# A change to a kernel

A Trainium2 kernel in raw Bass. Each change is traced through the code before it is run; then its result is given, and at the end why.

## The inputs

From the reference program:

~~~python
D_MODEL = 1024
BATCH = 1
SEQ = 1024
DEPTH = 2
CHUNK = 64
HEAD_DIM = 64
A_Q_HEADS = 8
A_KV_HEADS = 2
A_WINDOW = 128
A_WINDOW_CHUNKS = A_WINDOW // CHUNK
B_HEADS = 8
SB_BLOCK = 128
C_HEADS = 16
C_LEFT_CHUNKS = 8
C_REL_CLIP = 256
C_REL_SIZE = (CHUNK - 1) + C_REL_CLIP + 1
T5_BUCKETS = 32
T5_MAX_DIST = 128
N_GROUPS = 4
EXPERTS_PER_GROUP = 8
N_EXPERTS = N_GROUPS * EXPERTS_PER_GROUP
D_EXPERT = 512
MOE_TOP_K = 2
MOE_BLOCK = 128
DEEPNORM_ALPHA = (2 * DEPTH) ** 0.25
DEEPNORM_BETA = (8 * DEPTH) ** -0.25
LN_EPS = 1e-5
NEG_INF = -1e30
N_EVEN = (DEPTH + 1) // 2
N_ODD = DEPTH // 2
A_Q_W = A_Q_HEADS * HEAD_DIM
A_KV_W = A_KV_HEADS * HEAD_DIM
B_W = B_HEADS * HEAD_DIM
AB_SPLIT_SIZES = (A_Q_W, A_KV_W, A_KV_W, B_W, B_W, B_W)
AB_IN = sum(AB_SPLIT_SIZES)
AB_OUT = A_Q_W + B_W
C_W = C_HEADS * HEAD_DIM
kernel_name = "hybrid_swa_stickbreak_chunkattn_hmoe"
_drawn_inputs = setup_inputs
def setup_inputs(seed: int = 0) -> dict:
    key = jax.random.key(seed)
    ks = jax.random.split(key, 18)
    f32 = jnp.float32
    nrm = lambda k, shape, sc: jax.random.normal(k, shape, f32) * sc
    return {
        "x": nrm(ks[0], (BATCH, SEQ, D_MODEL), 1.0),
        "ab_w_in": nrm(ks[1], (N_EVEN, D_MODEL, AB_IN), D_MODEL ** -0.5),
        "ab_w_out": nrm(ks[2], (N_EVEN, AB_OUT, D_MODEL), AB_OUT ** -0.5 * DEEPNORM_BETA),
        "ab_sinks": nrm(ks[3], (N_EVEN, A_Q_HEADS), 0.5),
        "t5_bias": nrm(ks[4], (T5_BUCKETS, A_Q_HEADS), 0.5),
        "c_w_in": nrm(ks[5], (N_ODD, D_MODEL, 3 * C_W), D_MODEL ** -0.5),
        "c_w_out": nrm(ks[6], (N_ODD, C_W, D_MODEL), C_W ** -0.5 * DEEPNORM_BETA),
        "c_rel_bias": nrm(ks[7], (N_ODD, C_HEADS, C_REL_SIZE), 0.5),
        "ln_gain": 1.0 + nrm(ks[8], (DEPTH, 2, D_MODEL), 0.02),
        "ln_bias": nrm(ks[9], (DEPTH, 2, D_MODEL), 0.02),
        "moe_w_group": nrm(ks[10], (DEPTH, D_MODEL, N_GROUPS), D_MODEL ** -0.5),
        "moe_b_group": nrm(ks[11], (DEPTH, N_GROUPS), 0.01),
        "moe_w_router": nrm(ks[12], (DEPTH, N_GROUPS, D_MODEL, EXPERTS_PER_GROUP), D_MODEL ** -0.5),
        "moe_b_router": nrm(ks[13], (DEPTH, N_GROUPS, EXPERTS_PER_GROUP), 0.01),
        "moe_w_gate": nrm(ks[14], (DEPTH, N_EXPERTS, D_MODEL, D_EXPERT), D_MODEL ** -0.5),
        "moe_w_up": nrm(ks[15], (DEPTH, N_EXPERTS, D_MODEL, D_EXPERT), D_MODEL ** -0.5),
        "moe_w_down": nrm(ks[16], (DEPTH, N_EXPERTS, D_EXPERT, D_MODEL), D_EXPERT ** -0.5 * DEEPNORM_BETA),
    }
def setup_inputs(seed=0):
    import zlib
    import numpy as np
    out = dict(_drawn_inputs(seed))
    spreads = {}
    factors = {'ab_sinks': 25.416,
     'c_rel_bias': 2.957,
     'moe_b_group': 17.033,
     'moe_b_router': 7.258,
     't5_bias': 2.956}
    for name, (base, spread) in spreads.items():
        noise = np.random.default_rng([zlib.crc32(name.encode()), seed]).standard_normal(out[name].shape)
        drawn = base * np.exp(spread * noise) if base else spread * noise
        out[name] = jnp.asarray(drawn.astype(out[name].dtype))
    for name, factor in factors.items():
        out[name] = (out[name] * factor).astype(out[name].dtype)
    return out
~~~

## The kernel

This version passes the check below. Parts that the changes do not touch are left out, as marked.

~~~python
import math
from contextlib import ExitStack
import numpy as np
import concourse.bass as bass
import concourse.mybir as mybir
F32 = mybir.dt.float32
F32R = mybir.dt.float32r
BF16 = mybir.dt.bfloat16
I32 = mybir.dt.int32
ALU = mybir.AluOpType
ACT = mybir.ActivationFunctionType
AX = mybir.AxisListType
P = 128
SEQ = 1024
D = 1024
TILES = SEQ // P
CH = D // P
DH = 64
BANK = 512
CHUNK = 64
ALPHA = 4 ** 0.25
LN_EPS = 1e-5
NEG = -1e30
GROUPS, PER_GROUP = 4, 8
EXPERTS = GROUPS * PER_GROUP
FF = 512
FCH = FF // P
PAIRS = 2 * SEQ
EXTRA = PAIRS // P - 1
# ... lines 30 to 32 left out
SLOT_W = 4096
KB = 256
AT_X_HI, AT_X_LO, AT_ROWS, AT_WORK = 0, 32, 64, 96
AT_GATE = 185
# ... lines 37 to 59 left out
class Layer:
    def __init__(self, pairs, first, fills):
# ... lines 62 to 72 left out
        halves = [(i, g) for g in range(2) for i in first]
# ... lines 74 to 91 left out
        count = 0
# ... lines 93 to 102 left out
    def at(self, s):
# ... lines 104 to 108 left out
    def before(self, n):
# ... lines 110 to 131 left out
class Chain:
    def __init__(self, eng, sem, base=0):
        self.eng, self.sem, self.base, self.n = eng, sem, base, 0
    def link(self, ins):
        self.n += 1
        ins.then_inc(self.sem, 1)
        self.eng.wait_ge(self.sem, self.base + self.n)
def build(nc, x, ab_w_in, ab_w_out, ab_sinks, t5_bias, c_w_in, c_w_out, c_rel_bias, ln_gain, ln_bias,
          moe_w_group, moe_b_group, moe_w_router, moe_b_router, moe_w_gate, moe_w_up, moe_w_down, out):
    ctx = ExitStack()
    with ctx:
# ... lines 143 to 172 left out
        def place(kb, elements, dt=F32):
            names[0] += 1
            assert kb * 1024 + elements * (2 if dt == BF16 else 4) <= ARENA_KB * 1024
            return nc.alloc_sbuf_tensor_at(f"arena_{names[0]}", [P, elements], dt, offset=arena0 + int(kb * 1024))[:]
# ... lines 177 to 188 left out
        phase_sems = []
        def sems(*names):
            made = [nc.alloc_semaphore(n) for n in names]
            phase_sems.extend(made)
            return made
        def lasting_sems(*names):
            return [ctx.enter_context(nc.semaphore(n)) for n in names]
        def prime(pool, made):
            for m in made:
                pool.sem_inc(m, 1)
# ... lines 199 to 204 left out
        lines_a_out, lines_c_out, passed = lasting_sems("lines_a_out", "lines_c_out", "passed")
# ... lines 206 to 208 left out
        raw_in_of = [lasting_sems(*[f"raw_{m}_{layer}" for m in range(3)]) for layer in range(2)]
# ... lines 210 to 222 left out
        out_in = lasting_sems(*[f"out_in{c}" for c in range(CH)])
# ... lines 224 to 238 left out
        def split_lo(eng, tile, src, high):
            return eng.tensor_tensor(tile, src, high.bitcast(F32), ALU.subtract)
# ... lines 241 to 244 left out
        class Load:
            def __init__(self):
# ... lines 247 to 249 left out
                x_in = sems(*[f"x_in{t}" for t in range(TILES)])
# ... lines 251 to 337 left out
                def tensor(pe, project):
# ... lines 339 to 357 left out
                    pe.wait_ge(lo_kept, 2 * TILES)
                self.half_ready = lambda pe: pe.wait_ge(lo_kept, TILES)
                self.sync, self.gpsimd, self.scalar, self.vector, self.tensor = sync, gpsimd, scalar, vector, tensor
        def attention(layer, lead):
# ... lines 362 to 367 left out
            WK = AT_WORK
            w_hi = [place(WK + 89 + 8 * b, CH * P, F32R) for b in range(2)] + [place(WK + 16, CH * P, F32R)]
            w_lo = [place(WK + 93 + 8 * b, CH * P, F32R) for b in range(2)] + [place(WK + 24, CH * P, F32R)]
# ... lines 371 to 416 left out
            raw_in = raw_in_of[layer]
            B_TURN, B_PROJ, B_OUT = 4, 6, 7
            def need(eng, sem, n):
                if n > 0:
                    eng.wait_ge(sem, n)
# ... lines 422 to 440 left out
            def _(sp):
# ... lines 442 to 454 left out
                for n in range(len(plan.pairs)):
                    for at, i in enumerate(plan.fills[n]):
                        sp.wait_ge(lo_ready, i if plan.slot[i - 1] == plan.slot[i] else 1)
# ... lines 458 to 464 left out
            def _(pe):
                def project(i, g, part):
                    steps = ((w_hi[w_slot(i)], x_hi), (w_hi[w_slot(i)], x_lo), (w_lo[w_slot(i)], x_hi))
                    for a in range(12 * part, 12 * part + 12):
                        k, c = a // CH, a % CH
                        if a == 0:
                            need(pe, proj_kept, plan.nth[i, g] - (1 if i < plan.first else 0))
                            pe.wait_ge(hi_ready, i + 1)
                            if i == 0 and g == 0:
                                lead.half_ready(pe)
                        if k == 2 and c == 0:
                            pe.wait_ge(lo_ready, i + 1)
# ... lines 477 to 481 left out
                def scores(s):
# ... lines 483 to 490 left out
                    for a, w in places[0][1]:
                        for k, (qs, ks) in enumerate(((q_hi, k_hi), (q_lo, k_hi), (q_hi, k_lo))):
                            for h in range(2):
                                own = slice(DH * h, DH * (h + 1))
                                at = places[h][0] + a
# ... lines 496 to 555 left out
            def keep_turned(eng, copy, s, h, what):
# ... lines 557 to 560 left out
                copy(probs_t[s % 2][h][:, a:b], bank(B_TURN + h)[:, 0:b - a]).then_inc(t_copied[h], 1)
            def free_for(eng, i):
# ... lines 563 to 567 left out
                elif job.m == K and plan.before(n) is not None:
                    for h in range(2):
                        eng.wait_ge(s_ready[h], TILES * (plan.before(n) + 1))
            @block.scalar
            def _(act):
                def split_w(i):
                    act.wait_ge(raw_in[plan.slot[i]], plan.landed[i])
                    if i >= plan.first:
                        act.wait_ge(proj_done, plan.nth[i - 2, 1] + 1)
                    act.copy(w_hi[w_slot(i)], w_raw[plan.slot[i]]).then_inc(hi_ready, 1)
                def keep_half(i, g):
                    job = plan.jobs[i]
                    b, kv = job.pair.n % 2, job.pair.kv
                    cols = half_cols(g)
# ... lines 582 to 584 left out
                    if job.m == Q:
                        act.mul(q_hi[b][:, cols], job_bank(i, g), DH ** -0.5).then_inc(hi_kept, 1)
                    elif job.m == K:
                        act.copy(k_hi[kv][:, cols], job_bank(i, g)).then_inc(hi_kept, 1)
                    if g == 1 and plan.first <= i + 2 < len(plan.jobs):
                        split_w(i + 2)
                def keep_values(s, h):
                    pair, _ = plan.at(s)
                    act.wait_ge(t_ready[h], plan.group[s]["values"] + 1)
                    if plan.before(pair.n) is not None:
                        act.wait_ge(o_ready, TILES * (plan.before(pair.n) + 1))
                    act.copy(v_r[pair.kv][:, half_cols(h)], bank(B_TURN + h)).then_inc(t_copied[h], 1)
# ... lines 597 to 613 left out
                def begin(s):
                    for h in range(2):
                        if plan.at(s)[0].soft:
# ... lines 617 to 623 left out
                for s in range(plan.steps):
                    pair, t = plan.at(s)
# ... lines 626 to 629 left out
                    for h in range(2):
                        keep_turned(act, act.copy, s, h, "low")
# ... lines 632 to 634 left out
                    if high(pair, t) and not pair.soft:
                        for h in range(2):
                            keep_turned(act, act.copy, s, h, "high")
# ... lines 638 to 640 left out
            def _(dve):
                chain = Chain(dve, dve_seq)
                def split_w(i):
                    dve.wait_ge(hi_ready, i + 1)
                    split_lo(dve, w_lo[w_slot(i)], w_raw[plan.slot[i]], w_hi[w_slot(i)]).then_inc(lo_ready, 1)
                def keep_half(i, g):
                    job = plan.jobs[i]
                    b, kv = job.pair.n % 2, job.pair.kv
                    cols = half_cols(g)
# ... lines 650 to 653 left out
                    if job.m == Q:
                        dve.scalar_tensor_tensor(out=q_lo[b][:, cols], in0=job_bank(i, g), scalar=DH ** -0.5,
                                                 in1=q_hi[b][:, cols].bitcast(F32), op0=ALU.mult, op1=ALU.subtract
                                                 ).then_inc(proj_kept, 1)
                    elif job.m == K:
                        split_lo(dve, k_lo[kv][:, cols], job_bank(i, g), k_hi[kv][:, cols]).then_inc(proj_kept, 1)
                    else:
                        old = [n for m, n in plan.index if m == V and n < job.pair.n]
                        if old:
                            for h in range(2):
                                dve.wait_ge(t_ready[h], plan.group[TILES * max(old)]["values"] + 1)
                        dve.tensor_copy(v_t[:, cols], job_bank(i, g)).then_inc(proj_kept, 1)
                    if g == 1 and plan.first <= i + 2 < len(plan.jobs):
                        split_w(i + 2)
                def lower(s, h):
                    pair, t = plan.at(s)
# ... lines 670 to 685 left out
                def scale(s):
                    pair, t = plan.at(s)
                    for h in range(2):
                        dve.wait_ge(e_ready[h], s + 1)
                        ins = dve.reciprocal(recip[s % 2][h], rowsum[s % 2][h])
                    chain.link(ins)
# ... lines 692 to 694 left out
                def product(s, h):
                    pair, t = plan.at(s)
# ... lines 697 to 707 left out
                def keep_y(s):
                    pair, t = plan.at(s)
                    dve.wait_ge(o_ready, s + 1)
                    dve.tensor_copy(y_of(layer, pair.n)[:, half_cols(t // 4)], bank(B_OUT)).then_inc(y_kept, 1)
                def begin(s):
                    for h in range(2):
                        if plan.at(s)[0].soft:
# ... lines 715 to 724 left out
                if plan.at(0)[0].soft:
                    scale(0)
                for s in range(plan.steps):
                    pair, t = plan.at(s)
# ... lines 729 to 732 left out
                    if s + 1 < plan.steps and plan.at(s + 1)[0].soft:
# ... lines 734 to 743 left out
            def _(pool):
                lead.gpsimd(pool)
                chain = Chain(pool, pool_seq)
                for n in range(n_soft):
                    pool.wait_ge(bias_in[n % 2], 32 * (n // 2 + 1))
                    first = CHUNK if n_a else 0
                    for h in range(2):
# ... lines 751 to 753 left out
                        ins = pool.memset(bias[n % 2][h][CHUNK:P, width - first - CHUNK:width], NEG)
                    ins.then_inc(bias_ready, 1)
                if has_b:
                    pool.wait_ge(lo_ready, 3)
# ... lines 758 to 764 left out
                    for h in range(2):
                        ins = pool.memset(left[h][:, SEQ:SEQ + 1], 1.0)
                    ins.then_inc(consts_ready, 1)
                    pool.wait_ge(consts_ready, 1)
                    for s in range(soft_steps, plan.steps):
                        pair, t = plan.at(s)
# ... lines 771 to 802 left out
        AT_W_HI, AT_W_LO = AT_WORK + 12, AT_WORK + 44
        class MixerOut:
            def __init__(self, layer, moe):
                self.layer, self.moe = layer, moe
                n = f"_m{layer}"
                w_hi = place(AT_W_HI, CH * D, F32R).rearrange("p (c n) -> p c n", c=CH)
                w_lo = place(AT_W_LO, CH * D, F32R).rearrange("p (c n) -> p c n", c=CH)
                x_t = place(AT_WORK, D)
                gain_bias = place(AT_WORK + 4, 2 * D).rearrange("p (k n) -> p k n", k=2)
                (x_in, par_in, gain_in, yh_kept, yl_kept, wh_ready, wl_ready, mix_ready, added, var_ready, root_ready,
                 normed, x_turned, x_kept, x1_out, log_ready, log_kept, chain_sem, chosen_sent, rank_ready, ones_sent,
                 list_done, slots_ready, exp_sent, exp_done, count_done, extra_sent, extra_done, extras_ready) = sems(
                     *[s + n for s in (
                         "x_in", "par_in", "gain_in", "yh_kept", "yl_kept", "wh_ready", "wl_ready", "mix_ready", "added",
                         "var_ready", "root_ready", "normed", "x_turned", "x_kept", "x1_out", "log_ready",
                         "log_kept", "chain", "chosen_sent", "rank_ready", "ones_sent", "list_done", "slots_ready",
                         "exp_sent", "exp_done", "count_done", "extra_sent", "extra_done", "extras_ready")])
                self.x1_out, self.slots_ready, self.extras_ready = x1_out, slots_ready, extras_ready
                x_src = x[0] if layer == 0 else x2_dram
                N_PAR = 7
                T, G, E = TILES, GROUPS, EXPERTS
                most = 2 * max(len(group) for group in ROUTE_GROUPS)
                pen = Pen(AT_ROUTE)
                gmax, gkey, m1, m2, gap, gate, near = [pen(T) for _ in range(7)]
                gexp = pen(T * G).rearrange("p (t g) -> p t g", t=T)
# ... lines 828 to 836 left out
                assert pen.kb <= 184.5
                one = place(AT_CHOICE, ENTRIES * E, BF16).rearrange("p (f e) -> p f e", f=ENTRIES)
                rank = place(AT_CHOICE + 1, ENTRIES)
                count_row = place(AT_CHOICE + 1.25, E)
                pen = Pen(AT_GATE)
# ... lines 842 to 847 left out
                assert pen.kb <= AT_GATE + 16
# ... lines 849 to 851 left out
                def sync(sp):
# ... lines 853 to 872 left out
                    for k, src in enumerate((ln_gain, ln_bias)):
                        sp.dma_start(gain_bias[:, k, :], src[layer, 0:1, :].to_broadcast([P, D])
                                     ).then_inc(gain_in, 16)
                    sp.wait_ge(wl_ready, CH)
                    moe.fetch(sp, 0, 0)
                    for t in range(T):
                        sp.wait_ge(normed, t + 1)
                        sp.dma_start(x1_dram[t * P:(t + 1) * P, :], rows_all[:, t, :]).then_inc(x1_out, 16)
                    sp.wait_ge(mix_ready, T)
                def tensor(pe):
                    def router(t):
# ... lines 884 to 888 left out
                        mm.then_inc(x_turned, 1)
                    def route_logits(t):
# ... lines 891 to 898 left out
                        mm.then_inc(log_ready, 1)
                    def ranks(g):
# ... lines 901 to 903 left out
                        for i, t in enumerate(ROUTE_GROUPS[g]):
                            cols = rank_bank(g)[:, i * E:(i + 1) * E]
                            mm = pe.matmul(cols, before_bf[:], chosen[:, t, :], start=True, stop=(t == 0))
                            if t > 0:
                                mm = pe.matmul(cols, ones_bf[:], so_far[:, t, :], start=False, stop=True)
# ... lines 909 to 916 left out
                    def product(t, half, c, k, **more):
                        ys, w = ((x_hi, w_hi), (x_lo, w_hi), (x_hi, w_lo))[k]
# ... lines 919 to 975 left out
                def scalar(act):
                    for c in range(CH):
                        split_hi(act, x_hi[:, c, :], y_of(layer, c)).then_inc(yh_kept, 1)
                        act.wait_ge(out_in[c], out_landed[layer][c])
                        split_hi(act, w_hi[:, c, :], out_slots[c]).then_inc(wh_ready, 1)
                    def keep_turned(t):
                        act.wait_ge(x_turned, t + 1)
                        if t >= 1:
                            act.wait_ge(log_ready, t)
                        act.copy(x_t, bank(B_TURN, 2)).then_inc(x_kept, 1)
# ... lines 986 to 1000 left out
                def vector(dve):
                    chain = Chain(dve, chain_sem)
                    L = chain.link
                    for c in range(CH):
                        dve.wait_ge(yh_kept, c + 1)
                        split_lo(dve, x_lo[:, c, :], y_of(layer, c), x_hi[:, c, :]).then_inc(yl_kept, 1)
                        dve.wait_ge(wh_ready, c + 1)
                        split_lo(dve, w_lo[:, c, :], out_slots[c], w_hi[:, c, :]).then_inc(wl_ready, 1)
# ... lines 1009 to 1025 left out
                    def keep_logits(t):
                        dve.wait_ge(log_ready, t + 1)
                        dve.tensor_tensor(logits[:, t, :], bank(B_LOG)[:, 0:G + E], b_route[:], ALU.add
                                          ).then_inc(log_kept, 1)
                    def choose(g):
# ... lines 1031 to 1055 left out
                        for i in range(nt):
                            ins = dve.tensor_tensor(se[:, i, :].rearrange("p (g e) -> p g e", g=G),
                                                    logits[:, t0 + i, G:G + E].rearrange("p (g e) -> p g e", g=G),
                                                    gn[:, i, :].unsqueeze(2).to_broadcast([P, G, PER_GROUP]), ALU.add)
                        L(ins)
                        ones = [one[:, f0 + k * nt:f0 + (k + 1) * nt, :] for k in range(2)]
                        for k, top in enumerate((m1[:, ts], m2[:, ts])):
# ... lines 1063 to 1071 left out
                        ins = dve.tensor_tensor(chosen[:, ts, :], ones[0], ones[1], ALU.add)
                        for t in group[:-1]:
                            L(ins)
                            ins = dve.tensor_tensor(so_far[:, t + 1, :], so_far[:, t, :], chosen[:, t, :], ALU.add)
                        ins.then_inc(chosen_sent, 1)
                        dve.wait_ge(chosen_sent, g + 1)
                        t = group[-1]
                        ins = dve.tensor_tensor(so_far[:, t + 1, :], so_far[:, t, :], chosen[:, t, :], ALU.add)
                        if g == len(ROUTE_GROUPS) - 1:
                            ins.then_inc(chosen_sent, 1)
                        else:
                            L(ins)
# ... lines 1084 to 1200 left out
                def gpsimd(pool):
                    moe.prime(pool)
# ... lines 1203 to 1205 left out
                self.plan_extras, self.mark_extras, self.keep_extras = plan_extras, mark_extras, keep_extras
                self.list_extras = list_extras
        ln_pars = place(176, 2 * D).rearrange("p (k n) -> p k n", k=2)
        ln_in = lasting_sems("ln_in")[0]
        class Moe:
# ... lines 1211 to 1217 stand in the diff
                extra_names = ("x_raw", "x_hi_w", "x_w", "x_idx", "x_row", "x_turn", "x_colh", "x_cols", "x_up",
# ... lines 1219 to 1242 stand in the diff
                 xh_kept, xl_kept, act_ready, h_ready, ht_ready, hh_kept, hl_kept, y_act, y_dve, rows_ready,
                 res_free) = self.sems
# ... lines 1245 to 1250 stand in the diff
                rows_in, y_out = (rows_in0, rows_in1), (y_out0, y_out1)
                GATE, UP, DOWN = 0, 1, 2
                B_GATE, B_UP, B_XT, B_HT, B_Y = (0, 1), 2, 3, 5, 6
                pen = Pen(128)
                w_hi, w_lo = self.w_hi, self.w_lo
                rows = [pen(D) for _ in range(2)]
                c_hi = [pen(D, F32R) for _ in range(2)]
                c_lo = [pen(D, F32R) for _ in range(2)]
                res = [pen(D) for _ in range(2)]
                act_g, hid = pen(FF), pen(FF)
                h_hi, h_lo = pen(FF, F32R), pen(FF, F32R)
                token, row = [pen(8)[:, 0:1].bitcast(I32) for _ in range(2)]
                assert pen.kb <= AT_GATE - 12
                HALF = SLOT_W // 2
                def each(step):
                    for e in range(EXPERTS):
                        step(e, e // 2, e % 2, e == EXPERTS - 1)
                def extra_blocks(eng, body):
                    count = eng.value_load(plan[0:1, EXTRA:EXTRA + 1], min_val=0, max_val=EXTRA)
                    with eng.If(count > 0):
                        with eng.Fori(0, EXTRA) as j:
                            with eng.If(j < count):
                                body(j)
                    return count
                def has_gate(e):
                    return e < EXPERTS
                def column(block, k):
# ... lines 1278 to 1293 stand in the diff
                            for c in range(FCH):
                                mm = pe.matmul(bank(B_Y + s), hs[:, c * P:(c + 1) * P],
                                               ws[:, c * D + s * BANK:c * D + (s + 1) * BANK],
                                               start=(k == 0 and c == 0), stop=(k == 2 and c == FCH - 1),
                                               skip_group_check=True)
                    return mm
                def turn_rows(pe, b):
                    for g in range(2):
                        mm = transpose_group(pe, bank(B_XT + g), rows[b], 4 * g, 4, CH)
                    return mm
                block = open_block()
# ... lines 1305 to 1338 stand in the diff
                @block.gpsimd
                def _(pool):
                    def gather(b, token, sem):
                        pool.indirect_dma_start(out=rows[b], out_offset=None, in_=x1_dram,
                                                in_offset=bass.IndirectOffsetOnAxis(ap=token, axis=0),
                                                bounds_check=SEQ - 1, oob_is_err=False).then_inc(sem, 16)
                    def scatter(b, row, sem):
                        pool.indirect_dma_start(out=o_dram, out_offset=bass.IndirectOffsetOnAxis(ap=row, axis=0),
                                                in_=res[b], in_offset=None,
                                                bounds_check=PAIRS - 1, oob_is_err=False).then_inc(sem, 16)
                    before.gpsimd(pool)
                    for b in range(2):
                        ins = pool.memset(rows[b], 0.0)
                    ins.then_inc(rows_ready, 1)
                    pool.wait_ge(before.x1_out, 16 * TILES)
                    pool.wait_ge(before.slots_ready, 1)
# ... lines 1355 to 1369 left out
                    for e in range(EXPERTS):
                        if e + 3 < EXPERTS:
                            ahead(e + 3)
                        send(e)
                    def more(j):
                        pool.tensor_copy(row, column(j + EXPERTS, 1)).then_inc(x_row, 1)
                        pool.wait_ge(x_row, 1 + j + 1)
                        pool.tensor_copy(token, column(j + EXPERTS, 0)).then_inc(x_idx, 1)
# ... lines 1378 to 1385 left out
                    pool.wait_ge(before.extras_ready, 1)
# ... lines 1387 to 1389 left out
                def _(pe):
# ... lines 1391 to 1394 left out
                    def gate(e, b, mid=None):
                        def wait_hi():
                            pe.wait_ge(hi_ready[GATE], 1 + 2 * (e + 1))
                            pe.wait_ge(xl_kept, 1 + e + 1)
                        def wait_lo():
                            if mid:
                                mid()
                            pe.wait_ge(lo_ready[GATE], 1 + 2 * (e + 1))
                        mm_in(pe, GATE, b, B_GATE[b], wait_hi, wait_lo).then_inc(gate_done, 1)
                    before.tensor(pe)
# ... lines 1405 to 1407 left out
                    def step(e, i, b, last):
                        if not last:
                            turn(e + 1, i + b, 1 - b)
                        def up_hi():
                            pe.wait_ge(hi_ready[UP], 1 + 2 * (e + 1))
                            pe.wait_ge(h_ready, 1 + e)
                        mm_in(pe, UP, b, B_UP, up_hi,
                              lambda: pe.wait_ge(lo_ready[UP], 1 + 2 * (e + 1))).then_inc(up_done, 1)
# ... lines 1416 to 1421 left out
                        else:
                            gate(e + 1, 1 - b, turn_hidden)
                        def down_hi():
                            pe.wait_ge(hl_kept, 1 + e + 1)
# ... lines 1426 to 1432 stand in the diff
                    def more(j):
                        pe.wait_ge(x_rows_in, 16 * (j + 1))
                        pe.wait_ge(xl_kept, 1 + EXPERTS)
                        turn_rows(pe, 0).then_inc(x_turn, 1)
                        pe.wait_ge(x_cols, 1 + j + 1)
                        pe.wait_ge(x_w, 1 + j + 1)
                        mm_in(pe, GATE, 0, B_GATE[0], lambda: None, lambda: None)
                        mm_in(pe, UP, 0, B_UP, lambda: None, lambda: None).then_inc(x_up, 1)
                        pe.wait_ge(x_h, 1 + j + 1)
# ... lines 1442 to 1448 stand in the diff
                    pe.wait_ge(before.extras_ready, 1)
                    extra_blocks(pe, more)
                @block.scalar
                def _(act):
# ... lines 1453 to 1461 stand in the diff
                    before.exponentials(act)
                    act.wait_ge(before.x1_out, 16 * TILES)
                    act.wait_ge(xt_ready, 1 + 1)
                    act.copy(c_hi[0], bank(B_XT, 2)).then_inc(xh_kept, 1)
                    split(GATE, 1)
                    def step(e, i, b, last):
# ... lines 1468 to 1470 left out
                        if not last:
                            act.wait_ge(up_done, 1 + e)
                            act.wait_ge(xt_ready, 1 + e + 2)
                            act.copy(c_hi[1 - b], bank(B_XT, 2)).then_inc(xh_kept, 1)
                        split(DOWN, e)
                        if not last:
                            split(UP, e + 1)
                        act.wait_ge(ht_ready, 1 + e + 1)
                        act.wait_ge(down_done, 1 + e)
                        act.copy(h_hi, bank(B_HT)).then_inc(hh_kept, 1)
                        if has_gate(e + 2):
                            split(GATE, e + 2)
                        act.wait_ge(down_done, 1 + e + 1)
                        act.wait_ge(res_free, e + 1)
                        act.copy(res[b][:, 0:BANK], bank(B_Y)).then_inc(y_act, 1)
                    each(step)
                    def more(j):
                        for w in range(3):
# ... lines 1489 to 1495 stand in the diff
                        act.activation(act_g, bank(B_GATE[0]), ACT.Silu).then_inc(x_act, 1)
                        act.wait_ge(x_ht, 1 + j + 1)
                        act.copy(h_hi, bank(B_HT)).then_inc(x_hth, 1)
                    act.wait_ge(down_done, 1 + EXPERTS)
                    act.wait_ge(before.extras_ready, 1)
                    extra_blocks(act, more)
                @block.vector
                def _(dve):
# ... lines 1504 to 1510 stand in the diff
                            split_half(w, e, s)
                    def keep_cols(e, b):
                        dve.wait_ge(xh_kept, 1 + e + 1)
                        split_lo(dve, c_lo[b], bank(B_XT, 2), c_hi[b]).then_inc(xl_kept, 1)
                    before.vector(dve)
                    dve.wait_ge(before.x1_out, 16 * TILES)
                    split(GATE, 0)
                    split(UP, 0)
                    before.pair_weights(dve)
                    keep_cols(0, 0)
                    split(GATE, 1)
                    def step(e, i, b, last):
                        if not last:
                            keep_cols(e + 1, 1 - b)
                        split(DOWN, e)
# ... lines 1526 to 1529 left out
                        if not last:
                            split_half(UP, e + 1, 0)
                        dve.wait_ge(hh_kept, 1 + e + 1)
                        split_lo(dve, h_lo, bank(B_HT), h_hi).then_inc(hl_kept, 1)
                        if not last:
                            split_half(UP, e + 1, 1)
                        if has_gate(e + 2):
                            split(GATE, e + 2)
                        elif not last:
                            before.plan_extras(dve)
                        else:
                            before.mark_extras(dve)
                        dve.wait_ge(down_done, 1 + e + 1)
                        dve.wait_ge(res_free, e + 1)
                        dve.tensor_copy(res[b][:, BANK:2 * BANK], bank(B_Y + 1)).then_inc(y_dve, 1)
                    each(step)
# ... lines 1546 to 1552 stand in the diff
                        dve.wait_ge(x_act, 1 + j + 1)
                        dve.tensor_tensor(hid, act_g, bank(B_UP), ALU.mult).then_inc(x_h, 1)
                        dve.wait_ge(x_hth, 1 + j + 1)
                        split_lo(dve, h_lo, bank(B_HT), h_hi).then_inc(x_htl, 1)
                        dve.wait_ge(x_down, 1 + j + 1)
                        dve.tensor_copy(res[0], bank(B_Y, 2)).then_inc(x_y, 1)
                    before.keep_extras(dve)
                    dve.wait_ge(y_out[0], 8 * EXPERTS)
                    extra_blocks(dve, more)
        rows_in = lasting_sems(*[f"sum_rows{b}" for b in range(4)])
        class Combine:
            def __init__(self, layer):
                self.layer, self.last = layer, layer == 1
                self.firsts = [place(AT_WORK + kb, D) for kb in (44, 62, 70, 32)]
                self.seconds = [place(AT_WORK + kb, D) for kb in (48, 66, 74, 40)]
                self.rows = [place(AT_ROWS + 4 * t, D) for t in range(TILES)]
# ... lines 1569 to 1578 left out
            def begin(self):
# ... lines 1580 to 1589 left out
                def sync(sp):
                    for t in range(2, TILES):
# ... lines 1592 to 1597 left out
                    for t in range(TILES):
                        sp.wait_ge(shifted, t + 1)
                        sp.dma_start(dst[t * P:(t + 1) * P, :], rows[t]).then_inc(out_done, 16)
                    sp.wait_ge(out_done, 16 * TILES)
                def gpsimd(pool):
                    pool.wait_ge(ln_in, 32 * (layer + 1))
                    for t in range(TILES):
# ... lines 1605 to 1625 left out
                def scalar(act, split_w=None, keep_half=None):
# ... lines 1627 to 1631 left out
                    for t in range(TILES):
                        if t + 1 < TILES:
# ... lines 1634 to 1640 left out
                    act_norm(act, TILES - 1)
# ... lines 1642 to 1647 left out
                def vector(dve, split_w=None, keep_half=None):
                    chain = Chain(dve, chain_sem)
                    def keep_tile(t):
                        for g in (2 * t, 2 * t + 1):
                            dve.wait_ge(hi_kept, g + 1)
                            split_lo(dve, cols_of(x_lo, g % 2, g // 2), by_chunk(g % 2),
                                     cols_of(x_hi, g % 2, g // 2)).then_inc(lo_kept, 1)
                    for t in range(TILES):
# ... lines 1656 to 1663 left out
                    norm_scale(dve, TILES - 1, chain, root_ready, scale_ready)
# ... lines 1665 to 1671 left out
                def tensor(pe, project):
# ... lines 1673 to 1689 left out
                    pe.wait_ge(lo_kept, 2 * TILES)
                self.half_ready = lambda pe: pe.wait_ge(lo_kept, TILES)
# ... lines 1692 to 1708 left out
        def phase(f, *a):
# ... lines 1710 to 1713 left out
            past_sems.extend(phase_sems)
            phase_sems.clear()
# ... lines 1716 to 1738 left out
~~~

## The check

Each version is built for the chip and then run in the instruction-level simulator with its race detector on. The run must end, and the outputs must be finite and agree with the reference within bounds. A version can fail by a data race, a semaphore race, a deadlock, NaN or inf, wrong values, a read of memory that it has not written, or a refusal by the build. The simulator fills memory that was never written with NaN and refuses most reads of bytes that still belong to an earlier tile.

## Change 1, to the kernel above

~~~diff
--- before.py
+++ after.py
@@ -1211,7 +1211,8 @@
             def __init__(self, layer):
                 self.layer = layer
                 self.n = f"_e{layer}"
-                self.raw_in = [lasting_sems(f"raw{w}l{self.n}", f"raw{w}r{self.n}") for w in range(3)]
+                self.raw_in = [[[nc.alloc_semaphore(f"raw{w}{b}{s}{self.n}") for s in range(2)] for b in range(2)]
+                               for w in range(3)]
                 names = ("hi0", "hi1", "hi2", "lo0", "lo1", "lo2", "gate_done", "up_done", "down_done",
                          "xt_ready", "xh_kept", "xl_kept", "act_ready", "h_ready",
                          "ht_ready", "hh_kept", "hl_kept", "y_act", "y_dve", "rows_ready", "res_free")
@@ -1219,24 +1220,26 @@
                                "x_act", "x_h", "x_ht", "x_hth", "x_htl", "x_down", "x_y")
                 self.sems = [nc.alloc_semaphore(s + self.n) for s in names]
                 self.extra_sems = [nc.alloc_semaphore(s + self.n) for s in extra_names]
-                for halves in self.raw_in:
-                    prime(nc.gpsimd, halves)
-                self.raw = [place(AT_GATE, SLOT_W), place(0, SLOT_W), place(16, SLOT_W)]
+                at = [(AT_GATE, 80), (0, 96), (16, 112)]
+                self.raw = [[place(kb, SLOT_W) for kb in two] for two in at]
+                self.w_lo = [[place(kb, SLOT_W, F32R) for kb in two] for two in at]
                 self.w_hi = [place(32 + 16 * w, SLOT_W, F32R) for w in range(3)]
-                self.w_lo = [place(80 + 16 * w, SLOT_W, F32R) for w in range(3)]
                 self.src = [moe_w_gate[layer].rearrange("e (p c) f -> e p (c f)", c=CH),
                             moe_w_up[layer].rearrange("e (p c) f -> e p (c f)", c=CH),
                             moe_w_down[layer].rearrange("e (p c) n -> e p (c n)", c=FCH)]
             def prime(self, pool):
                 res_free = self.sems[-1]
                 prime(pool, self.sems + self.extra_sems + [res_free])
-            def fetch_half(self, sp, e, w, s, sem=None):
+            def fetch_half(self, sp, e, w, s, b, sem=None):
                 cols = slice(s * SLOT_W // 2, (s + 1) * SLOT_W // 2)
-                sp.dma_start(self.raw[w][:, cols], self.src[w][bass.ds(e, 1), :, cols].rearrange("o p n -> (o p) n")
-                             ).then_inc(sem if sem is not None else self.raw_in[w][s], 16)
-            def fetch(self, sp, e, w, sem=None):
+                sp.dma_start(self.raw[w][b][:, cols], self.src[w][bass.ds(e, 1), :, cols].rearrange("o p n -> (o p) n")
+                             ).then_inc(sem if sem is not None else self.raw_in[w][b][s], 16)
+            def fetch(self, sp, e, w):
                 for s in range(2):
-                    self.fetch_half(sp, e, w, s, sem)
+                    self.fetch_half(sp, e, w, s, e % 2)
+            def fetch_extra(self, sp, e, w, sem):
+                for s in range(2):
+                    self.fetch_half(sp, e, w, s, 0, sem)
             def run(self, before, combine):
                 n = self.n
                 (hi0, hi1, hi2, lo0, lo1, lo2, gate_done, up_done, down_done, xt_ready,
@@ -1245,6 +1248,7 @@
                 (x_raw, x_hi_w, x_w, x_idx, x_row, x_turn, x_colh, x_cols, x_up, x_act, x_h, x_ht, x_hth, x_htl,
                  x_down, x_y) = self.extra_sems
                 phase_sems.extend(self.sems + self.extra_sems)
+                phase_sems.extend(sem for buffers in self.raw_in for halves in buffers for sem in halves)
                 rows_in0, rows_in1, y_out0, y_out1, x_rows_in, x_out, rows_sent = sems(
                     *[s + n for s in ("rows_in0", "rows_in1", "y_out0", "y_out1", "x_rows", "x_out", "rows_sent")])
                 hi_ready, lo_ready, used = (hi0, hi1, hi2), (lo0, lo1, lo2), (gate_done, up_done, down_done)
@@ -1278,16 +1282,16 @@
                     return slot_rows[:, bass.ds(block, 1), k:k + 1].rearrange("p o k -> p (o k)")
                 def mm_in(pe, w, b, o, wait_hi, wait_lo):
                     wait_hi()
-                    for k, (cs, ws) in enumerate(((c_hi[b], w_hi[w]), (c_lo[b], w_hi[w]), (c_hi[b], w_lo[w]))):
+                    for k, (cs, ws) in enumerate(((c_hi[b], w_hi[w]), (c_lo[b], w_hi[w]), (c_hi[b], w_lo[w][b]))):
                         if k == 2:
                             wait_lo()
                         for c in range(CH):
                             mm = pe.matmul(bank(o), cs[:, c * P:(c + 1) * P], ws[:, c * FF:(c + 1) * FF],
                                            start=(k == 0 and c == 0), stop=(k == 2 and c == CH - 1))
                     return mm
-                def mm_down(pe, wait_hi, wait_lo):
+                def mm_down(pe, b, wait_hi, wait_lo):
                     wait_hi()
-                    for k, (hs, ws) in enumerate(((h_hi, w_hi[DOWN]), (h_lo, w_hi[DOWN]), (h_hi, w_lo[DOWN]))):
+                    for k, (hs, ws) in enumerate(((h_hi, w_hi[DOWN]), (h_lo, w_hi[DOWN]), (h_hi, w_lo[DOWN][b]))):
                         if k == 2:
                             wait_lo()
                         for s in range(2):
@@ -1305,34 +1309,35 @@
                 @block.sync
                 def _(sp):
                     before.sync(sp)
-                    for w in (1, 2):
-                        self.fetch(sp, 0, w)
-                    sp.wait_ge(lo_ready[GATE], 1 + 2)
+                    self.fetch(sp, 0, UP)
+                    sp.wait_ge(before.x1_out, 16 * TILES)
                     self.fetch(sp, 1, GATE)
+                    self.fetch(sp, 0, DOWN)
+                    self.fetch(sp, 1, UP)
                     def refill(w, e):
-                        for s in range(2):
-                            sp.wait_ge(lo_ready[w], 1 + 2 * (e - 1) + s + 1)
-                            self.fetch_half(sp, e, w, s)
-                    for e in range(EXPERTS - 2):
-                        refill(UP, e + 1)
-                        refill(GATE, e + 2)
-                        refill(DOWN, e + 1)
-                    refill(UP, EXPERTS - 1)
-                    refill(DOWN, EXPERTS - 1)
+                        sp.wait_ge(used[w], 1 + e - 1)
+                        self.fetch(sp, e, w)
+                    refill(GATE, 2)
+                    self.fetch(sp, 1, DOWN)
+                    for e in range(2, EXPERTS):
+                        refill(UP, e)
+                        if has_gate(e + 1):
+                            refill(GATE, e + 1)
+                        refill(DOWN, e)
                     for k, src in enumerate((ln_gain, ln_bias)):
                         sp.dma_start(ln_pars[:, k, :], src[self.layer, 1:2, :].to_broadcast([P, D])
                                      ).then_inc(ln_in, 16)
                     def more(j):
                         e = sp.value_load(plan[0:1, bass.ds(j, 1)], min_val=0, max_val=EXPERTS - 1)
-                        sp.wait_ge(x_w, 1 + j)
+                        sp.wait_ge(x_down, 1 + j)
                         settle(sp)
                         for w in range(3):
-                            self.fetch(sp, e, w, x_raw)
+                            self.fetch_extra(sp, e, w, x_raw)
                     for w in range(3):
-                        sp.wait_ge(lo_ready[w], 1 + 2 * EXPERTS)
+                        sp.wait_ge(used[w], 1 + EXPERTS)
                     sp.wait_ge(before.extras_ready, 1)
                     count = extra_blocks(sp, more)
-                    sp.wait_ge(x_w, 1 + count)
+                    sp.wait_ge(x_down, 1 + count)
                     settle(sp)
                     sp.wait_ge(rows_sent, 1)
                     combine.first_rows(sp)
@@ -1426,7 +1431,7 @@
                             pe.wait_ge(hi_ready[DOWN], 1 + 2 * (e + 1))
                             pe.wait_ge(y_act, 1 + e)
                             pe.wait_ge(y_dve, 1 + e)
-                        mm_down(pe, down_hi, lambda: pe.wait_ge(lo_ready[DOWN], 1 + 2 * (e + 1))
+                        mm_down(pe, b, down_hi, lambda: pe.wait_ge(lo_ready[DOWN], 1 + 2 * (e + 1))
                                 ).then_inc(down_done, 1)
                     each(step)
                     before.list_extras(pe)
@@ -1442,7 +1447,7 @@
                         transpose_group(pe, bank(B_HT), hid, 0, FCH, FCH).then_inc(x_ht, 1)
                         pe.wait_ge(x_htl, 1 + j + 1)
                         pe.wait_ge(x_y, 1 + j)
-                        mm_down(pe, lambda: None, lambda: None).then_inc(x_down, 1)
+                        mm_down(pe, 0, lambda: None, lambda: None).then_inc(x_down, 1)
                     pe.wait_ge(h_ready, 1 + EXPERTS)
                     pe.wait_ge(y_act, 1 + EXPERTS)
                     pe.wait_ge(y_dve, 1 + EXPERTS)
@@ -1453,9 +1458,9 @@
                     def split(w, e):
                         act.wait_ge(used[w], 1 + e)
                         for s in range(2):
-                            act.wait_ge(self.raw_in[w][s], 1 + 16 * (e + 1))
+                            act.wait_ge(self.raw_in[w][e % 2][s], 16 * (e // 2 + 1))
                             cols = slice(s * HALF, (s + 1) * HALF)
-                            act.copy(w_hi[w][:, cols], self.raw[w][:, cols]).then_inc(hi_ready[w], 1)
+                            act.copy(w_hi[w][:, cols], self.raw[w][e % 2][:, cols]).then_inc(hi_ready[w], 1)
                     before.scalar(act)
                     split(GATE, 0)
                     split(UP, 0)
@@ -1489,7 +1494,7 @@
                             if w == 0:
                                 act.wait_ge(x_raw, 1 + 96 * (j + 1))
                                 act.wait_ge(x_down, 1 + j)
-                            act.copy(w_hi[w], self.raw[w]).then_inc(x_hi_w, 1)
+                            act.copy(w_hi[w], self.raw[w][0]).then_inc(x_hi_w, 1)
                         act.wait_ge(x_turn, 1 + j + 1)
                         act.copy(c_hi[0], bank(B_XT, 2)).then_inc(x_colh, 1)
                         act.wait_ge(x_up, 1 + j + 1)
@@ -1504,7 +1509,7 @@
                     def split_half(w, e, s):
                         cols = slice(s * HALF, (s + 1) * HALF)
                         dve.wait_ge(hi_ready[w], 1 + 2 * e + s + 1)
-                        split_lo(dve, w_lo[w][:, cols], self.raw[w][:, cols], w_hi[w][:, cols]
+                        split_lo(dve, w_lo[w][e % 2][:, cols], self.raw[w][e % 2][:, cols], w_hi[w][:, cols]
                                  ).then_inc(lo_ready[w], 1)
                     def split(w, e):
                         for s in range(2):
@@ -1546,7 +1551,7 @@
                     def more(j):
                         for w in range(3):
                             dve.wait_ge(x_hi_w, 1 + 3 * j + w + 1)
-                            ins = split_lo(dve, w_lo[w], self.raw[w], w_hi[w])
+                            ins = split_lo(dve, w_lo[w][0], self.raw[w][0], w_hi[w])
                         ins.then_inc(x_w, 1)
                         dve.wait_ge(x_colh, 1 + j + 1)
                         split_lo(dve, c_lo[0], bank(B_XT, 2), c_hi[0]).then_inc(x_cols, 1)
~~~

### Trace

**Step 1. The hunks in order.**
- `self.raw_in` becomes three operands × two buffers × two halves of semaphores from `nc.alloc_semaphore`. It was `lasting_sems` before.
- The priming of `raw_in` is removed. `self.raw` and `self.w_lo` each become two buffers at `at = [(AT_GATE, 80), (0, 96), (16, 112)]`, so both names cover the same bytes. `w_hi` stays at 32, 48 and 64 KB.
- `fetch_half`, `fetch` and the new `fetch_extra` choose the buffer, which is `e % 2`, or 0 for extras.
- `run` adds the new semaphores to `phase_sems`.
- `mm_in` and `mm_down` read `w_lo[w][b]`.
- The SP stream gets a new order. Its waits move from `lo_ready` and `x_w` to `before.x1_out`, `used[w]` and `x_down`.
- ACT and DVE splits address buffer `e % 2`. ACT's raw waits become `16 * (e // 2 + 1)`.
- Extras use buffer 0 everywhere.

**Step 2. Space and overlap within the MoE.**
Each buffer holds 4096 four-byte elements, 16 KB. GATE has 185..201 and 80..96, UP has 0..16 and 96..112, DOWN has 16..32 and 112..128. `w_hi` takes 32..80, and `pen = Pen(128)` starts at 128. These ranges are disjoint. 201 KB was already reached by the old raw GATE, so the arena's limit does not move.

**Step 3. Is the in-place split legal?**
`split_lo(dve, w_lo[w][e % 2][:, cols], self.raw[w][e % 2][:, cols], w_hi[w][:, cols])` writes the bytes it reads as its first source, at identical addresses. It is a `tensor_tensor`, for which the Trainium skill gives only the 1× and 2×_1P modes. The half-way second-port order that harms shifted overlaps therefore does not arise. All operands are 128-partition SBUF. The ACT copy has read raw before `hi_ready` rises, and DVE waits for that. Closed.

**Step 4. Semaphore values.**
Nothing primes `raw_in`, and the waits have lost their 1. Expert 0 waits 16 on buffer 0, expert 1 waits 16 on buffer 1, expert 2 waits 32 on buffer 0, and expert 31 waits 256 on buffer 1. Each half has one DMA per expert, so the totals match.
Could two DMAs in flight share a semaphore? The fetch of e waits `used[w] >= 1 + e - 1`. Primed at 1, that value arrives when expert e-2 has been multiplied, which needs its fetch to have landed. The two are ordered. For e = 2 the wait is 2, so expert 0 is done; for e = 31 it is 31, so expert 29 is done.

**Step 5. Can the SP stream deadlock?**
SP issues UP 0, waits `x1_out`, then issues GATE 1, DOWN 0 and UP 1. `refill(GATE, 2)` needs gate(0), which depends only on GATE 0. DOWN 1 follows freely. At e = 2 the order is UP 2 after up(0), GATE 3 after gate(1), DOWN 2 after down(0). PE runs gate(1) inside step 0 before down(0), with GATE 1 already sent. At e = 31 there is no GATE 32, since `has_gate(32)` is false. UP 31 waits for up(29) and DOWN 31 for down(29). No cycle appears.

**Step 6. Extras.**
SP waits `used[w] >= 1 + EXPERTS` for all three, then `x_down >= 1 + j`. Extra j therefore overwrites buffer 0 only after extra j-1's last product. `x_raw` receives six increments of 16, 96 per block, as ACT expects. PE waits `x_w` before reading `w_lo[w][0]`. Closed.

**Step 7. What do the early fetches overwrite from the mixer?**
Before the change, the first ungated MoE DMAs wrote only 185, 0 and 16 KB, while 80..128 was `w_lo`, written by DVE after `before.vector(dve)` and the `x1_out` wait. Now DMAs write 80..128 directly, gated on SP alone.
- The mixer's `w_hi` is `place(AT_W_HI, CH * D, F32R)` with `AT_W_HI` = 96 + 12 = 108, covering 108..140. Its last readers are the mix products, and SP ends `before.sync` with `sp.wait_ge(mix_ready, T)`. Closed for those reads.
- `gain_bias` is at 100..108. Normalisation consumes it before `normed`, for which SP waits.
- `x_t = place(AT_WORK, D)` is at 96..100. UP's second buffer is 96..112, so it contains all of `x_t`.

**Step 8. Is the last use of `x_t` ordered before `self.fetch(sp, 1, UP)`?**
ACT writes it with `act.copy(x_t, bank(B_TURN, 2)).then_inc(x_kept, 1)` after `x_turned >= t + 1`. The router matmuls then read it and raise `log_ready`. ACT's own `log_ready >= t` guard at tile t protects the buffer from reuse.
For tile 7, SP holds `normed >= 8`, `x1_out >= 128`, `mix_ready >= 8` and `wl_ready`. `x1_out` is incremented by the store of `rows_all[:, t, :]`, issued once `normed` reaches t + 1. That store reads SBUF and writes DRAM, and involves neither PE nor ACT. The router of tile 7 turns normalised rows, so it runs beside that store. Lines 884 to 888 and 891 to 898 are left out, but the printed ACT write of `x_t` and its handshakes with the router do not feed `x1_out`.
SP waits for no `x_turned`, `x_kept`, `log_ready` or `log_kept` before the four fetches. Could a MoE wait supply the edge? The first `used` wait, `refill(GATE, 2)`, comes after `fetch(sp, 1, UP)`, too late. Queue position behind GATE 1 and DOWN 0 gives nothing either, since it orders no PE or ACT access. The DMA write to 96..100 is unordered against ACT's write and PE's read of `x_t` for tile 7.

**Step 9. The same question for GATE's second buffer.**
80..96 would hold tiles 4..7 of `rows_all` if it lies at `AT_ROWS` = 64, but its placement line is left out. The router's turn of tile 7 would then read 92..96, and `x1_out` covers only the store's read. This is likely a second instance, met one fetch earlier. The `x_t` case rests on printed addresses.

**Step 10. Remaining places.**
DVE's `w_lo` writes and PE's third-pass reads are ordered by `lo_ready`. The next fetch into that buffer is ordered by `used`. The semaphore total cannot be formed from the printed lines.

**Step 11. Weighing.**
Steady-state double buffering, counts and in-place subtraction hold. The weak spot is the handover from mixer to MoE, where a wait for the row stores stands in for a wait for the router. A detector that needs an ordering edge should report the weight DMA against the router's buffers. The forecast is a data race; the remaining doubt is whether an omitted line orders the router before those stores.

Verdict before the run: it fails with a data race (chance of passing: 12 in 100).

### Result

The version failed with a data race.

~~~text
RaceCondition: Single-core race (core 0)
WRITE(arena_64_5492) without proper synchronization with prior op READ(arena_3_51) which is PE instruction #2778, but this WRITE is only synchronized with PE instructions through #2771. The current op is SDMA packets on HWDGE queue of SP (qSPDynamicHW) engines 0,1,2,3,4,5,6,7,8,9,10,11,12,13,14,15 (#81 on engine 0).
Prior Instruction I-7066 :  PE Matmult wait:S[x_kept_m0]>=7 out=[dt.float32@psum_set+2048:[[4096, 128], [1, 128]]] in=[dt.float32@ident_set:[[128, 128], [1, 128]], dt.float32@arena_3_51_set+7168:[[8192, 128], [8, 128]]] start_tensor_calc=True stop_tensor_calc=True is_transpose=True tile_size=(128, 128) tile_position=(0, 0) 
Current Instruction I-5639 :  SP DMACopy out=[dt.float32@arena_64_5492_set+2048:[[4096, 128], [1, 2048]]] in=[dt.float32@in_moe_w_gate_set+526336:[[4096, 128], [1, 2048]]] queue=qSPDynamicHW mode=Copy oob_is_err=True cce_op=AluOpType.bypass single_packet=False ant_dge_precooked=True  update:S[raw011_e0]+=16
~~~

## Trying a fix

Step 9 found it: `raw011_e0` is GATE, buffer 1, half 1; source offset 526336 is expert 1; `arena_3_51`+7168 is row tile 7. PE #2778 lies beyond the synchronised #2771. SP needs `log_ready >= TILES`, which also closes step 8's `x_t` case.

~~~diff
--- before.py
+++ after.py
@@ -819,4 +819,5 @@
                          "exp_sent", "exp_done", "count_done", "extra_sent", "extra_done", "extras_ready")])
                 self.x1_out, self.slots_ready, self.extras_ready = x1_out, slots_ready, extras_ready
+                self.log_ready = log_ready
                 x_src = x[0] if layer == 0 else x2_dram
                 N_PAR = 7
@@ -1312,4 +1313,5 @@
                     self.fetch(sp, 0, UP)
                     sp.wait_ge(before.x1_out, 16 * TILES)
+                    sp.wait_ge(before.log_ready, TILES)
                     self.fetch(sp, 1, GATE)
                     self.fetch(sp, 0, DOWN)
~~~

The logits of tile 7 follow its turn and ACT's write of `x_t`, so the eighth `log_ready` orders GATE 1 and UP 1 after both buffers' last uses. DVE's `t + 1` waits show an unprimed count of one per tile. The router needs no later SP fetch, so no cycle forms. No space or semaphore is added. An omitted buffer in 80..128, or a later handover, could still hide a second race. Chance of passing: 82 in 100.

The patched version passed the check.

The pass bears out the cause; the patched version was not run on a chip. It cures the fault with somewhat more order than needed: of the added order GATE 1 needs only the last turn, and DOWN 0 (16..32 KB), queued behind the new wait, needs none, so it can no longer overlap the last logits. That the logits follow the turn and `x_kept` rests on left-out router lines. `x_t` was not tested alone.

## Why change 1 failed

The deciding rule, from the message, is that a write needs an ordering edge after every earlier read of the same bytes. `x1_out` shows that the stores to `x1_dram` finished reading the rows, not that PE did. Before the change these bytes were `w_lo`, written by DVE after `before.vector(dve)`, whose `keep_logits` waits `log_ready`; its calls are in left-out lines. A chip could be harmed by change 1: nothing stops the DMA from landing first and handing expert weights to tile 7's router.

The trace in hindsight. The forecast was right. Step 9 found the reported pair, GATE's second buffer against the turn of tile 7. It rested on the left-out placement of `rows_all`, which the message's offset supports; step 8 found the missing edge.

Step 9 says "met one fetch earlier": the order is GATE 1, DOWN 0, UP 1, so it is two fetches earlier. Step 5 says gate(0) "depends only on GATE 0": it waits `xl_kept`, and ACT and DVE split UP 0 before filling `c_hi[0]` and `c_lo[0]`, so UP 0 is needed too. UP 0 is fetched earlier, so no deadlock follows.

Step 7's claim on `gain_bias` rested on left-out lines. Step 8's `x_t` race is not shown by the message; the patched version orders it with the same `log_ready` wait.

To carry over. When a DMA prefetch moves onto bytes of the preceding phase, list every engine that still reads or writes them and find an edge from each one's last access. A finished store of the same rows proves that the store has read them and that what it waited for is done, not that another reader has finished.
